# A change to a kernel

A Trainium2 kernel in raw Bass. Each change is traced through the code before it is run; then its result is given, and at the end why.

## The inputs

From the reference program:

~~~python
D_MODEL = 2048
BATCH = 1
SEQ = 256
DEPTH = 1
DEC_BATCH = 8
DEC_SEQ = 8
PAST_LEN = 2048
PAGE_SIZE = 128
HEAD_DIM = 128
POOL_WINDOWS = (2, 4, 8, 16)
N_POOL_GROUPS = len(POOL_WINDOWS)
POOL_WIDTH = D_MODEL // 4
POOL_GROUP_DIM = POOL_WIDTH // N_POOL_GROUPS
POOL_HIST = max(POOL_WINDOWS) - 1
CONV_WIDTH = 3 * D_MODEL // 8
N_CONV_HEADS = CONV_WIDTH // HEAD_DIM
SHORT_CONV = 3
SGU_WIDTH = 3 * D_MODEL // 8
N_SGU_HEADS = SGU_WIDTH // HEAD_DIM
SGU_HEAD_DIM = HEAD_DIM
CHUNK = 128
MIX_WIDTH = POOL_WIDTH + CONV_WIDTH + SGU_WIDTH
IN_WIDTH = POOL_WIDTH + 3 * CONV_WIDTH + 2 * SGU_WIDTH
D_FF = 11 * D_MODEL // 4
FFN_CONV = 3
EPS = 1e-6
kernel_name = "hybrid_pool_shortconv_chunkgmlp_decoder_step"
_drawn_inputs = setup_inputs
def setup_inputs(seed: int = 0) -> dict:
    key = jax.random.key(seed)
    ks = jax.random.split(key, 24)
    f32 = jnp.float32
    nrm = lambda k, shape, scale: (jax.random.normal(k, shape, f32) * scale)
    gain = lambda k, shape: 1.0 + 0.05 * jax.random.normal(k, shape, f32)
    return {
        "x_prompt": nrm(ks[0], (BATCH, SEQ, D_MODEL), 1.0),
        "x_sample": nrm(ks[1], (DEC_BATCH, DEC_SEQ, D_MODEL), 1.0),
        "state_pool": nrm(ks[2], (DEPTH, DEC_BATCH, POOL_HIST, POOL_WIDTH), 1.0),
        "state_conv": nrm(ks[3], (DEPTH, DEC_BATCH, SHORT_CONV - 1, CONV_WIDTH), 1.0),
        "state_ffn": nrm(ks[4], (DEPTH, DEC_BATCH, FFN_CONV - 1, D_FF), 1.0),
        "g_mix_pre": gain(ks[5], (DEPTH, D_MODEL)),
        "g_mix_post": gain(ks[6], (DEPTH, D_MODEL)),
        "g_ffn_pre": gain(ks[7], (DEPTH, D_MODEL)),
        "g_ffn_post": gain(ks[8], (DEPTH, D_MODEL)),
        "w_in": nrm(ks[9], (DEPTH, D_MODEL, IN_WIDTH), D_MODEL ** -0.5),
        "pool_w": nrm(ks[10], (DEPTH, N_POOL_GROUPS, POOL_GROUP_DIM, POOL_GROUP_DIM), POOL_GROUP_DIM ** -0.5),
        "pool_scale": gain(ks[11], (DEPTH, POOL_WIDTH)),
        "conv_w": nrm(ks[12], (DEPTH, SHORT_CONV, CONV_WIDTH), SHORT_CONV ** -0.5),
        "sgu_norm": gain(ks[13], (DEPTH, SGU_WIDTH)),
        "sgu_w": nrm(ks[14], (DEPTH, N_SGU_HEADS, CHUNK, CHUNK), CHUNK ** -0.5),
        "sgu_b": gain(ks[15], (DEPTH, N_SGU_HEADS, CHUNK)),
        "w_out": nrm(ks[16], (DEPTH, MIX_WIDTH, D_MODEL), MIX_WIDTH ** -0.5),
        "ffn_up": nrm(ks[17], (DEPTH, D_MODEL, 2 * D_FF), D_MODEL ** -0.5),
        "ffn_conv_w": nrm(ks[18], (DEPTH, FFN_CONV, D_FF), FFN_CONV ** -0.5),
        "ffn_conv_b": nrm(ks[19], (DEPTH, D_FF), 0.02),
        "ffn_down": nrm(ks[20], (DEPTH, D_FF, D_MODEL), D_FF ** -0.5),
    }
def setup_inputs(seed=0):
    import zlib
    import numpy as np
    out = dict(_drawn_inputs(seed))
    spreads = {}
    factors = {'pool_scale': 3.035, 'ffn_conv_b': 4.976, 'sgu_b': 2.771}
    for name, (base, spread) in spreads.items():
        noise = np.random.default_rng([zlib.crc32(name.encode()), seed]).standard_normal(out[name].shape)
        drawn = base * np.exp(spread * noise) if base else spread * noise
        out[name] = __import__('jax').numpy.asarray(drawn.astype(out[name].dtype))
    for name, factor in factors.items():
        out[name] = (out[name] * factor).astype(out[name].dtype)
    return out
~~~

## The kernel

This version passes the check below. Parts that the changes do not touch are left out, as marked.

~~~python
from contextlib import ExitStack
import concourse.bass as bass
from concourse import mybir
F32 = mybir.dt.float32
F32R = mybir.dt.float32r
ACT = mybir.ActivationFunctionType
ALU = mybir.AluOpType
P = 128
EPS = 1e-6
WINDOWS = (2, 4, 8, 16)
def hybrid_layer(nc, x_prompt, x_sample, state_pool, state_conv, state_ffn, g_mix_pre, g_mix_post,
                 g_ffn_pre, g_ffn_post, w_in, pool_w, pool_scale, conv_w, sgu_norm, sgu_w, sgu_b,
# ... lines 13 to 15 left out
    SEQ, D = x_prompt.shape[1:]
    NB, TB = x_sample.shape[:2]
    TS = NB * TB
    T = SEQ + TS
    KD = D // P
    NPOOL = len(WINDOWS)
    NCONV = conv_w.shape[2] // P
# ... lines 23 to 27 left out
    NG = NF // GROUPS
    TT = [(0, P), (P, P), (2 * P, TS)]
# ... lines 30 to 33 left out
    U0 = CG0 + NCONV
# ... lines 35 to 41 left out
    C_FFN = C_OUT + KD
# ... lines 43 to 45 left out
    PIECES = [(0, 4), (4, NG - 8), (NG - 4, 4)]
# ... lines 47 to 54 left out
    CHUNK_B, TILE_B = KD * P * 4, T * 4
# ... lines 56 to 75 left out
    raw = sb("raw", [P, 4 * KD * P])
    w_hi = sb("w_hi", [P, 2 * KD * P], F32R)
    w_lo = sb("w_lo", [P, 2 * KD * P], F32R)
    xT = sb("xT", [P, KD * T])
    a_hi = sb("a_hi", [P, KD * T], F32R)
    a_lo = sb("a_lo", [P, KD * T], F32R)
# ... lines 82 to 84 left out
    ident = sb("ident", [P, P])
    ones = sb("ones", [P, P])
    vec = sb("vec", [P, 268])
# ... lines 88 to 107 left out
    x_tok = sb("x_tok", [P, 3, D], where="m_hi")
    sgu_raw = sb("sgu_raw", [P, NSGU, P], where="m_lo", plus=11264)
    ffn_raw = sb("ffn_raw", [P, 6, P], where="m_lo", plus=11264 + 3072)
    vec_raw = sb("vec_raw", [P, 3, P], where="f", plus=12 * TILE_B)
# ... lines 112 to 117 left out
    vs_tok = sb("vs_tok", [TS, NSGU * P], where="m_lo", plus=8192)
# ... lines 119 to 124 left out
    HW = T + TS
# ... lines 126 to 130 left out
    y_tok = sb("y_tok", [P, 3, D], where="a_hi")
    f_tok = [sb(f"f_tok{n}", [P, 512], where="a_hi" if n < 8 else "m_lo",
# ... lines 133 to 135 left out
    gain = sb("gain", [P, 512], where="raw", plus=spare)
    junk = sb("junk", [P, 512], where="raw", plus=spare + 2048)
    s_low = sb("s_low", [TS, 512], where="raw", plus=spare + 4096)
    f_tok += [sb("f_last0", [P, 512], where="m_lo", plus=NG * TILE_B + 2048),
              sb("f_last1", [P, 512], where="m_lo", plus=NG * TILE_B + 4096),
              sb("f_last2", [P, 512], where="raw", plus=spare + 6144)]
    ssq = sb("ssq", [P, 4], where="conv_hist")
    rest = sb("rest", [P, 4], where="conv_hist", plus=32)
# ... lines 144 to 149 stand in the diff
        mm = [ctx.enter_context(nc.psum_tensor(f"mm{i}", [P, 512], F32)) for i in range(2)]
        tb = [ctx.enter_context(nc.psum_tensor(f"tb{i}", [P, 512], F32)) for i in range(6)]
        mp = [m[:, 0:SEQ] for m in mm]
        ms = [m[:, SEQ:T].rearrange("p (b t) -> p b t", b=NB) for m in mm]
        landed = [sem(f"landed{i}") for i in range(2)]
        w_hi_done = sem("w_hi_done")
# ... lines 156 to 162 stand in the diff
        consts = sem("consts")
        vecs_t = sem("vecs_t")
        vecs_done = sem("vecs_done")
        hists_t = sem("hists_t")
        hists_done = sem("hists_done")
# ... lines 168 to 173 left out
        x_turned = sem("x_turned")
        a_hi_done = sem("a_hi_done")
        x_copied = [sem(f"x_copied{i}") for i in range(2)]
        a_lo_done = sem("a_lo_done")
# ... lines 178 to 230 left out
        UNITS += [(WIDE, "f", QD - 2, i) for i in range(3)]
        X_TURNED = 1 + max(n for n, u in enumerate(UNITS) if u[1] == "x")
        Y_POOL = [(0, 2), (1, 2), (0, 0), (2, 1)]
        Y_ORDER = [(2, 2), (3, 2), (1, 0), (2, 0), (3, 0), (0, 1), (1, 1), (3, 1)]
        LEAVING = [(2, 2), (0, 2), (3, 2), (1, 0), (1, 2), (2, 0), (3, 0), (0, 0), (0, 1), (1, 1),
# ... lines 236 to 254 stand in the diff
                flat[:, bass.ds(i * HW + lo, hi - lo)]
        def col(k):
            return vec[:, k:k + 1] if type(k) is int else vec[:, bass.ds(k, 1)]
        def samples(t, start, width, lo, hi):
            return t[:, start:start + NB * width].rearrange("p (b w) -> p b w", b=NB)[:, :, lo:hi]
        V_MIX_PRE, V_MIX_POST, V_FFN_PRE, V_FFN_POST = 0, KD, 2 * KD, 3 * KD
# ... lines 261 to 263 left out
        V_FCONV = V_POOL + NPOOL
        V_FBIAS = V_FCONV + 3 * NF
        N_VEC0 = V_FCONV
        N_VEC1 = 2 * NF
        def stage_vecs(q):
# ... lines 269 to 274 stand in the diff
                rows += n
            fc = ffn_conv_w[0].rearrange("i (j c) -> (i j) c", c=P)
            yield q.dma_start(vec_raw[0:2 * NF, 1, :], fc[0:2 * NF, :])
            yield q.dma_start(vec_raw[0:NF, 2, :], fc[2 * NF:3 * NF, :])
            yield q.dma_start(vec_raw[NF:2 * NF, 2, :], ffn_conv_b[0].rearrange("(j c) -> j c", c=P))
        def stage(q):
            yield q.dma_start(pool_raw[:, :, :], state_pool[0].rearrange("b r (g c) -> (b r) g c", c=P))
            yield q.dma_start(conv_raw[:, :], state_conv[0].rearrange("b r (j c) -> j (b r) c", c=P))
            yield q.dma_start(sgu_raw[:, :, :], sgu_w[0].rearrange("h q s -> q h s"))
            sf = state_ffn[0].rearrange("b r (j c) -> j (b r) c", c=P)
            for n in range(6):
                m = min(8, NF - 8 * n)
                yield q.dma_start(ffn_raw[0:16 * m, n, :], sf[8 * n:8 * n + m])
            yield q.dma_start(pool_w_sb[:, :, :], pool_w[0].rearrange("g c d -> c g d"))
            yield q.dma_start(sgu_bias[:, :, :],
# ... lines 290 to 293 left out
        def _(sp):
            up = ffn_up[0].rearrange("(k p) n -> p k n", p=P)
            win_v = w_in[0].rearrange("(k p) n -> p k n", p=P)
            wout_v = w_out[0].rearrange("(k p) n -> p k n", p=P)
            down = ffn_down[0].rearrange("(k p) n -> p k n", p=P)
            def wcols(view, b):
                return view[:, :, b * P:(b + 1) * P] if type(b) is int else view[:, :, bass.ds(b * P, P)]
            def load(q, e, src, blocks=KD, width=P):
                if type(q) is not int or q >= 1:
                    sp.wait_ge(w_hi_done, 4 * q + 2 * e - 3)
                off = (q % 2) * (2 * KD * P) + e * KD * P
# ... lines 305 to 320 stand in the diff
                d.then_inc(staged, 16)
            for e in range(2):
                load(1, e, wcols(win_v, U0 + 2 + e))
            with sp.Fori(2, NSGU) as q:
                for e in range(2):
                    load(q, e, wcols(win_v, U0 + 2 * q + e))
            for g in range(NPOOL):
                c = C_POOL + g
                load(c // 2, c % 2, wcols(win_v, POOL0 + g))
            with sp.Fori(0, NCONV // 2) as i:
                for n in range(6):
                    load(C_CONV // 2 + 3 * i + n // 2, n % 2,
                         wcols(win_v, (H0, CG0, BG0)[n % 3] + 2 * i + n // 3))
            with sp.Fori(0, KD // 2) as i:
                for e in range(2):
                    load(C_OUT // 2 + i, e, wcols(wout_v, 2 * i + e))
            sp.wait_ge(states_done, 1)
            n_stored = 0
            sp.dma_start(new_pool_prompt[0, 0].rearrange("r (g c) -> g r c", c=P),
                         state_out[0:NPOOL * PH, 0, :]).then_inc(stored, 16)
            for g in range(NPOOL):
                sp.dma_start(new_pool_sample[0, :, PH - TB:PH, g * P:(g + 1) * P],
                             state_out[(g % 2) * TS:(g % 2 + 1) * TS, 1 + g // 2, :]).then_inc(stored, 16)
            sp.dma_start(new_conv_prompt[0, 0].rearrange("r (j c) -> j r c", c=P),
                         state_out[0:NCONV * CH, 3, :]).then_inc(stored, 16)
            sp.dma_start(new_conv_sample[0].rearrange("b r (j c) -> j (b r) c", c=P),
                         state_out[0:NCONV * NB * CH, 4, :]).then_inc(stored, 16)
            n_stored += NPOOL + 3
            def load_group(g, n_pairs):
                with sp.Fori(0, NG) as i:
                    q = C_FFN // 2 + g * (PER_GROUP // 2) + i
                    load(q, 0, wcols(up, g * NG + i))
                    load(q, 1, wcols(up, NF + g * NG + i))
                with sp.Fori(0, n_pairs) as i:
                    q = C_FFN // 2 + g * (PER_GROUP // 2) + NG + i
                    for e in range(2):
                        rows = down[:, g * NG:(g + 1) * NG] if type(g) is int else \
                            down[:, bass.ds(g * NG, NG)]
                        load(q, e, rows[:, :, bass.ds((2 * i + e) * P, P)], NG)
            with sp.Fori(0, GROUPS - 1) as g:
# ... lines 361 to 365 left out
            sp.wait_ge(w_lo_done, 4 * q_end)
            sp.dma_start(gain[:, :], g_ffn_post[:, WIDE * P:D].to_broadcast([P, 512])).then_inc(gain_b_in, 16)
            sp.wait_ge(taken, 1 + max(n for n, u in enumerate(UNITS) if u[1] == "state"))
# ... lines 369 to 371 left out
            for n in range(6):
                m = min(8, NF - 8 * n)
                sp.dma_start(nf[8 * n:8 * n + m], ffn_out[0:16 * m, 1 + n, :]).then_inc(stored, 16)
            n_stored += 7
            for k4, i in LEAVING:
                done, n = (y_done, Y_ORDER.index((k4, i)) + 1) if (k4, i) in Y_ORDER else \
                    (y_pool_done, Y_POOL.index((k4, i)) + 1)
                t0, nt = TT[i]
                cs = slice(k4 * 512, (k4 + 1) * 512)
                sp.wait_ge(done, n)
                dst = y_prompt[0, t0:t0 + P, cs] if i < 2 else \
                    y_sample.rearrange("b t d -> (b t) d")[:, cs]
                sp.dma_start(dst, y_tok[0:nt, i, cs]).then_inc(stored, 16)
                n_stored += 1
            sp.wait_ge(stored, 16 * n_stored)
        @block.tensor
        def _(pe):
            def passes(out, e, k, hi, lo, start, stop, ready_hi=None, ready_lo=None):
                s = slice((e * KD + k) * P, (e * KD + k + 1) * P)
                hi = h_tile(k, 0, T) if hi is h_hi else tile(hi, k)
                if ready_hi:
                    pe.wait_ge(*ready_hi)
                pe.matmul(out, w_hi[:, s], hi, start=start, stop=False)
                pe.matmul(out, w_lo[:, s], hi, start=False, stop=False)
                if ready_lo:
                    pe.wait_ge(*ready_lo)
                return pe.matmul(out, w_hi[:, s], tile(lo, k), start=False, stop=stop)
            def chunk(q, e, hi, lo, order, ready_hi=None, ready_lo=None, beside=None, bank=None,
                      hurry=False):
                pe.wait_ge(w_lo_done, 4 * q + 2 * e + 2 - hurry)
                if bank is None and (type(q) is not int or q >= 1):
                    pe.wait_ge(drained[e], q)
                out = (bank or mm[e])[:, 0:T]
                for n, k in enumerate(order):
                    if hurry and n == KD // 2:
                        pe.wait_ge(w_lo_done, 4 * q + 2 * e + 2)
                    for small in (beside or {}).get(n, ()):
                        small()
                    last = passes(out, e, k, hi, lo, n == 0, n == len(order) - 1,
                                  ready_hi and ready_hi(n), ready_lo and ready_lo(n))
                last.then_inc(used, 1)
            def pair(q, hi, lo, order, ready_hi=None, ready_lo=None):
                for e in range(2):
                    chunk(q, e, hi, lo, order, ready_hi, ready_lo)
            def token_sums(n):
# ... lines 417 to 421 left out
                tiles = TT if n == 4 else [(0, P), (P, P), (T - P, P)]
                bank = mm[1] if n == 4 else tb[5]
# ... lines 424 to 426 left out
                for i, (t0, nt) in enumerate(tiles):
                    for part in parts:
                        last = pe.matmul(bank[0:nt, i:i + 1], part[:, t0:t0 + nt], ones[:, 0:1],
                                         start=(part is acc), stop=(part is parts[-1]))
                last.then_inc(total, 1)
            def spread_r(n):
                pe.wait_ge(diag_done, n + 1)
                pe.matmul(tb[5][:, 64:64 + P], ones[:, :], diag[:, 0, :], start=True, stop=True)
                pe.matmul(tb[5][:, 64 + P:64 + SEQ], ones[:, :], diag[:, 1, :], start=True, stop=True)
# ... lines 436 to 459 stand in the diff
                for j, (n, o) in enumerate(((N_VEC0, 0), (N_VEC1, N_VEC0), (N_VEC1, N_VEC0 + N_VEC1))):
# ... lines 461 to 467 stand in the diff
                n = NCONV * NB * CH
                pe.transpose(tb[2][:, 0:n], conv_raw[:, :], ident[0:n, 0:n])
                for j in range(NSGU):
                    pe.transpose(tb[3 + j // 4][:, (j % 4) * P:(j % 4 + 1) * P], sgu_raw[:, j, :], ident[:, :])
                for j in range(6):
# ... lines 473 to 475 left out
                    last = pe.transpose(o, ffn_raw[0:n, j, :], ident[0:n, 0:n])
                last.then_inc(hists_t, 1)
            def corners():
                pe.wait_ge(tril_done, 1)
                pe.wait_ge(sel_done, 1)
# ... lines 481 to 487 stand in the diff
            token_sums(0)
            chunk(C_V // 2, 0, a_hi, a_lo, order)
            chunk(C_V // 2, 1, a_hi, a_lo, order, beside={1: [lambda: spread_r(0)]})
            with pe.Fori(C_V // 2 + 1, C_POOL // 2) as q:
                pair(q, a_hi, a_lo, order)
# ... lines 493 to 498 left out
            def turn_v(j):
                if j >= 2:
                    pe.wait_ge(v_tok_done, j - 1)
                for i, (t0, n) in enumerate(TT):
                    last = pe.transpose(tb[j % 2][0:n, i * P:(i + 1) * P],
                                        f[:, (NSGU + j) * T + t0:(NSGU + j) * T + t0 + n], ident[:, :])
                last.then_inc(v_turned, 1)
# ... lines 506 to 520 left out
            chunk(C_POOL // 2, 0, a_hi, a_lo, order, beside={12: [lambda: token_sums(1)]})
            chunk(C_POOL // 2, 1, a_hi, a_lo, order, beside={2: [lambda: spread_r(1)]})
# ... lines 523 to 538 left out
            pe.transpose(tb[1][0:NCONV * NB * CH, 0:P], conv_tail_s[:, :], ident[:, :]).then_inc(states_t, 1)
# ... lines 540 to 553 left out
            q0, LAG = C_FFN // 2, 6
            pe.wait_ge(states_done, 1)
            for n in range(KD + LAG):
                for e, k in ((0, n), (1, n - LAG)):
                    if not 0 <= k < KD:
                        continue
                    if k == 0:
                        pe.wait_ge(w_lo_done, 4 * q0 + 2 * e + 2)
                    last = passes(tb[e][:, 0:T], e, k, a_hi, a_lo, k == 0, k == KD - 1,
                                  *((a_hi_done, KD + k + 1), (a_lo_done, KD + k + 1)) if e == 0 else ())
                    if k == KD - 1:
                        last.then_inc(used, 1)
            chunk(q0 + 1, 0, a_hi, a_lo, order, beside={9: [lambda: token_sums(3)]}, bank=tb[2],
                  hurry=True)
# ... lines 568 to 577 left out
            def turn_unit(n):
# ... lines 579 to 584 left out
                if what == "state":
# ... lines 586 to 588 left out
                    for j in range(3) if k4 == 0 else range(3, 6):
                        r, o = (P if j < 5 else 64), (j + 1 if k4 == 0 else j - 3) * P
                        last = pe.transpose(bank[0:r, o:o + P], ffn_tail_s[:, j * P:j * P + r], ident[:, :])
                else:
# ... lines 593 to 595 left out
                    t0, nt = TT[i]
                    for k in range(4):
                        o = (4 * k4 + k) * T + t0
                        last = pe.transpose(bank[0:nt, k * P:(k + 1) * P], src[:, o:o + nt], ident[:, :])
                last.then_inc(turned, 1)
            g = GROUPS - 1
            row_bank = (tb[4], tb[5], mm[0])
            def seed_rows(i):
                t0 = TT[i][0]
# ... lines 605 to 613 left out
            def rows(i, j):
                k0, nk = PIECES[j]
                hi_w, lo_w, base = ((w_hi, w_lo, 0), (wx_hi, wx_lo, 0), (w_hi, w_lo, KD * P))[j]
                t0, nt = TT[i]
                out = row_bank[i]
                for k in range(k0, k0 + nk):
# ... lines 620 to 623 left out
                    if i < 2:
                        pe.matmul(out[:, :], hi, whi, start=False, stop=False)
                        pe.matmul(out[:, :], hi, wlo, start=False, stop=False)
                        last = pe.matmul(out[:, :], m_lo[:, k * T + t0:k * T + t0 + nt], whi,
                                         start=False, stop=end)
                    else:
                        both = h_tile(k, SEQ, HW)
                        if k == 0:
                            pe.matmul(out[:, :], both, whi, start=True, stop=False)
                            pe.matmul(out[0:TS, :], hi, wlo, start=False, stop=False)
                            continue
                        pe.matmul(out[0:TS, :], hi, wlo, start=False, stop=False)
                        last = pe.matmul(out[:, :], both, whi, start=False, stop=end)
                return last
            for m in range(WIDE):
                mine = [n for n, u in enumerate(UNITS) if u[0] == m]
                beside = {3 + 2 * x: [lambda n=n: turn_unit(n)] for x, n in enumerate(mine)}
                if m >= WIDE - 2:
                    beside[8] = [lambda i=m - WIDE + 2: seed_rows(i)]
                chunk(C_FFN // 2 + g * (PER_GROUP // 2) + NG + m // 2, m % 2, h_hi, m_lo, range(NG),
                      ready_h(h_hi_done, g), ready_h(h_lo_done, g), beside)
            pe.wait_ge(drained[0], q_end)
            for j in range(len(PIECES)):
                pe.wait_ge(w_lo_done, 4 * q_end + 2 * j + 2)
                last = rows(2, j)
                if j == 2:
                    last.then_inc(rows_done, 1)
                if j == 1:
                    add_samples()
                last = rows(0, j)
                if j == 2:
                    last.then_inc(rows_done, 1)
                if j == 0:
                    for n, u in enumerate(UNITS):
                        if u[0] == WIDE:
                            turn_unit(n)
                if j == 1:
                    pe.wait_ge(drained[1], q_end)
                    token_sums(4)
            for j in range(len(PIECES)):
                last = rows(1, j)
# ... lines 665 to 670 stand in the diff
                if type(q) is not int or q >= 1:
                    act.wait_ge(used, 2 * q + e - 1)
                off = (q % 2) * (2 * KD * P) + e * KD * P
                half = blocks * P // 2
                for h in range(2):
                    o = off + h * half
                    src = raw[:, o:o + half] if type(q) is int else raw[:, bass.ds(o, half)]
                    d = e * KD * P + h * half
                    act.activation(w_hi[:, d:d + half], src, ACT.Copy).then_inc(w_hi_done, 1)
            def root(n):
                act.wait_ge(meaned, n + 1)
                act.activation(cols[:, 1, 0:3], cols[:, 0, 0:3], ACT.Sqrt).then_inc(rooted, 1)
            def keep_r(n):
# ... lines 684 to 704 stand in the diff
            for c in range(2):
                keep_u(c, c, c)
                split_hi(1, c)
            with act.Fori(1, NSGU // 2) as q:
                for e in range(2):
                    keep_u(2 * q + e, 2 * q + e, e)
                    split_hi(q + 1, e)
            root(0)
            keep_r(0)
            with act.Fori(C_V // 2, C_POOL // 2) as q:
                for e in range(2):
                    split_hi(q + 1, e)
            def pool_hi(g):
                act.wait_ge(pool_mm, g + 1)
                act.activation(tile(m_hi, g), tb[4][:, 0:T], ACT.Copy,
                               scale=col(V_POOL + g)).then_inc(m_hi_done, 1)
            def take_v(j):
# ... lines 722 to 724 left out
                act.activation(v_tok[:, j % 2, :], tb[j % 2][:, 0:SEQ], ACT.Copy)
                act.activation(vs_tok[:, j * P:(j + 1) * P], tb[j % 2][0:TS, SEQ:SEQ + P],
                               ACT.Copy).then_inc(v_tok_done, 1)
            def sgu_hi(j):
                act.wait_ge(mix_ready, j + 1)
                act.activation(tile(m_hi, M_SGU + j), tile(vT, NSGU + j), ACT.Copy).then_inc(m_hi_done, 1)
            q0 = C_POOL // 2
            root(1)
            split_hi(q0 + 1, 0)
            keep_r(1)
            split_hi(q0 + 1, 1)
# ... lines 736 to 743 left out
            with act.Fori(0, NCONV // 2) as i:
                for n in range(6):
                    if n % 3 == 2:
                        act.wait_ge(mix_ready, NSGU + 2 * i + n // 3 + 1)
                        act.activation(tile(m_hi, M_CONV + 2 * i + n // 3), hs[:, :],
                                       ACT.Copy).then_inc(m_hi_done, 1)
                    split_hi(C_CONV // 2 + 3 * i + (n + 3) // 2, (n + 1) % 2)
            def take_out(c, m, e):
                act.wait_ge(used, c + 1)
                act.wait_ge(summed, SUMMED[1] + m)
                act.activation(sq[:, :], mm[e][:, 0:T], ACT.Square).then_inc(squared, 1)
                act.activation(tile(f, m), mm[e][:, 0:T], ACT.Copy,
                               scale=col(V_MIX_POST + m)).then_inc(drained[e], 1)
            act.wait_ge(zz_free, NPOOL)
            act.wait_ge(zc_free, NCONV + 1)
            for e in range(2):
# ... lines 760 to 762 left out
                if e == 0:
# ... lines 764 to 769 left out
                    act.activation(state_out[0:NCONV * NB * CH, 4, :], tb[1][0:NCONV * NB * CH, 0:P],
                                   ACT.Copy).then_inc(states_done, 1)
# ... lines 772 to 780 left out
            for k in range(KD):
                act.wait_ge(x1_done, k + 1)
                act.activation(tile(a_hi, k), tile(xT, k), ACT.Copy,
                               scale=col(V_FFN_PRE + k)).then_inc(a_hi_done, 1)
                act.activation(tile(f, k), tile(xT, k), ACT.Square).then_inc(squared, 1)
# ... lines 786 to 791 left out
            def up_step(g, i, n, early=False, blocks=KD):
# ... lines 793 to 797 left out
                act.activation(gel[:, SEQ:T].rearrange("p (b t) -> p b t", b=NB),
                               samples(yf, LC, WC, 0, TB), ACT.Gelu_apprx_tanh,
                               bias=col(V_FBIAS + n)).then_inc(gelu_done, 1)
                act.wait_ge(h_ready, n + 1)
                act.activation(h_tile(i, 0, T), val[:, :], ACT.Copy).then_inc(h_hi_done, 1)
# ... lines 803 to 808 left out
            def group(g, last):
# ... lines 810 to 817 left out
                def take_unit(n):
# ... lines 819 to 821 left out
                    if what == "x":
                        act.activation(y_tok[0:nt, i, k4 * 512:(k4 + 1) * 512], bank[0:nt, :],
                                       ACT.Copy).then_inc(taken, 1)
                    elif what == "f":
                        act.activation(f_tok[3 * k4 + i][0:nt, :], bank[0:nt, :], ACT.Copy).then_inc(taken, 1)
                    elif k4 == 0:
                        act.activation(ffn_out[0:NF * CH, 0, :], bank[0:NF * CH, 0:P], ACT.Copy)
                        act.activation(ffn_out[:, 1:4, :].rearrange("p a c -> p (a c)"),
                                       bank[:, P:4 * P], ACT.Copy).then_inc(taken, 1)
                    else:
                        act.activation(ffn_out[:, 4:6, :].rearrange("p a c -> p (a c)"),
                                       bank[:, 0:2 * P], ACT.Copy)
                        act.activation(ffn_out[0:64, 6, :], bank[0:64, 2 * P:3 * P],
                                       ACT.Copy).then_inc(taken, 1)
                def split_wide(j):
                    act.wait_ge(landed[j % 2], 16 * (q_end + j // 2) + 16)
                    if j == 1:
                        act.wait_ge(turned, X_TURNED)
                    else:
                        act.wait_ge(used, 2 * q_end - 1 + j // 2)
# ... lines 842 to 844 left out
                    for h in range(2):
                        act.activation(dst[:, base + h * half:base + (h + 1) * half],
                                       raw[:, off + h * half:off + (h + 1) * half],
                                       ACT.Copy).then_inc(w_hi_done, 1)
                act.preload_act_table(ACT.Sqrt)
                for m in range(WIDE):
# ... lines 851 to 862 left out
                    act.activation(tile(f, m), tile(f, m), ACT.Copy,
                                   scale=col(V_FFN_POST + m)).then_inc(f_gained, 1)
# ... lines 865 to 869 left out
            def square_rows(x):
                i = TILES[x]
                nt = TT[i][1]
                if i == 2:
                    act.wait_ge(s_full, 1)
                    rows = f_tok[11][0:TS, :]
                else:
                    act.wait_ge(rows_done, x + 1)
                    rows = tb[4 + i][:, :]
# ... lines 879 to 909 left out
        def _(dve):
            def split_lo(q, e, blocks=KD):
                off = (q % 2) * (2 * KD * P) + e * KD * P
                half = blocks * P // 2
                for h in range(2):
                    dve.wait_ge(w_hi_done, 4 * q + 2 * e + h + 1)
                    o = off + h * half
                    src = raw[:, o:o + half] if type(q) is int else raw[:, bass.ds(o, half)]
                    d = slice(e * KD * P + h * half, e * KD * P + (h + 1) * half)
                    dve.tensor_tensor(w_lo[:, d], src, w_hi[:, d].bitcast(F32),
                                      ALU.subtract).then_inc(w_lo_done, 1)
# ... lines 921 to 925 left out
            def stats(n, width):
# ... lines 927 to 934 left out
                dve.tensor_tensor(diag[:, :, :],
                                  ident[:, :].rearrange("p (a c) -> p a c", a=1).to_broadcast([P, 3, P]),
                                  r.rearrange("p (a c) -> p a c", c=1).to_broadcast([P, 3, P]),
                                  ALU.mult).then_inc(diag_done, 1)
            dve.wait_ge(consts, 1)
            dve.tensor_copy(sel[:, :].rearrange("s (b t) -> s b t", b=NB),
# ... lines 941 to 964 stand in the diff
            dve.tensor_copy(conv_hist[:, :], tb[2][:, 0:96])
            dve.tensor_copy(ws[:, 0:4, :].rearrange("p j q -> p (j q)"), tb[3][:, :])
# ... lines 967 to 974 stand in the diff
            stats(0, D)
            dve.wait_ge(corner_mm, 1)
            dve.tensor_copy(bd[:, :, :, :],
                            tb[0][0:TS, 0:NSGU * TB].rearrange("s (j a q) -> s j a q", j=NSGU, a=1)
                            .to_broadcast([TS, NSGU, NB, TB])).then_inc(corner_done, 1)
            dve.wait_ge(r_done, 1)
            with dve.Fori(C_V // 2, C_POOL // 2) as q:
                for e in range(2):
                    dve.wait_ge(used, 2 * q + e + 1)
                    dve.tensor_tensor(tile(vT, 2 * q + e), mm[e][:, 0:T], r_x[:, :],
                                      ALU.mult).then_inc(drained[e], 1)
                    split_lo(q + 1, e)
            def fill_zz(g, c, e):
                dve.wait_ge(used, c + 1)
# ... lines 989 to 996 left out
            def pool_windows(g):
# ... lines 998 to 1006 left out
                dve.scalar_tensor_tensor(out=pooled[:, 0:SEQ], in0=src[:, PH:LP], scalar=1.0 / w,
                                         in1=zz[:, PH:LP], op0=ALU.mult, op1=ALU.subtract)
# ... lines 1009 to 1013 left out
                dve.tensor_tensor(pooled[:, 0:16], pooled[:, 0:16], zz[:, PH:PH + 16],
                                  ALU.subtract).then_inc(pooled_done, 1)
                dve.wait_ge(pooled_done, g + 1)
            def pool_lo(g):
                dve.wait_ge(m_hi_done, READY.index(g) + 1)
                dve.scalar_tensor_tensor(out=tile(m_lo, g), in0=tb[4][:, 0:T], scalar=col(V_POOL + g),
                                         in1=tile(m_hi, g).bitcast(F32), op0=ALU.mult,
                                         op1=ALU.subtract).then_inc(m_lo_done, 1)
# ... lines 1022 to 1035 left out
            def gate_lo(j):
                dve.wait_ge(m_hi_done, READY.index(M_SGU + j) + 1)
                dve.tensor_tensor(tile(m_lo, M_SGU + j), tile(f, NSGU + j),
                                  tile(m_hi, M_SGU + j).bitcast(F32), ALU.subtract).then_inc(m_lo_done, 1)
# ... lines 1040 to 1064 left out
            with dve.Fori(0, NCONV // 2) as i:
                q = C_CONV // 2 + 3 * i
                for h2 in range(2):
# ... lines 1068 to 1075 left out
                    dve.wait_ge(used, 2 * q + n + 1)
                    dve.tensor_tensor(hs[:, :], mm[e][:, 0:T], r_x[:, :], ALU.mult).then_inc(drained[e], 1)
# ... lines 1078 to 1082 left out
                    dve.wait_ge(used, 2 * q + n + 1)
# ... lines 1084 to 1100 left out
                    dve.wait_ge(used, 2 * q + n + 1)
                    dve.tensor_tensor(hs[:, :], mm[e][:, 0:T], r_x[:, :], ALU.mult).then_inc(drained[e], 1)
# ... lines 1103 to 1108 left out
                    dve.tensor_tensor(tile(m_lo, M_CONV + j), hs[:, :],
                                      tile(m_hi, M_CONV + j).bitcast(F32),
                                      ALU.subtract).then_inc(m_lo_done, 1)
# ... lines 1112 to 1138 left out
            def x1_lo(k):
                dve.wait_ge(a_hi_done, KD + k + 1)
                dve.scalar_tensor_tensor(out=tile(a_lo, k), in0=tile(xT, k), scalar=col(V_FFN_PRE + k),
                                         in1=tile(a_hi, k).bitcast(F32), op0=ALU.mult,
                                         op1=ALU.subtract).then_inc(a_lo_done, 1)
            AHEAD = 3
# ... lines 1145 to 1149 left out
            def sum_squares(dst, k0, n):
                dve.wait_ge(squared, KD + k0 + n)
# ... lines 1152 to 1164 left out
            def up_step(g, i, n, early=False, blocks=KD):
                q = C_FFN // 2 + g * (PER_GROUP // 2) + i
                gate_mm, val_mm = tb[2 * i:2 * i + 2] if early else mm
                dve.wait_ge(used, 2 * q + 1)
# ... lines 1169 to 1188 left out
                dve.wait_ge(used, 2 * q + 2)
# ... lines 1190 to 1197 left out
                dve.tensor_tensor(tile(m_lo, i), val[:, :], h_tile(i, 0, T).bitcast(F32),
                                  ALU.subtract).then_inc(h_lo_done, 1)
# ... lines 1200 to 1202 left out
            def add_down(q, e, m):
                dve.wait_ge(used, 2 * q + e + 1)
                dve.tensor_tensor(tile(f, m), mm[e][:, 0:T], tile(f, m), ALU.add).then_inc(drained[e], 1)
# ... lines 1206 to 1209 left out
            def group(g, last):
# ... lines 1211 to 1225 left out
                def split_wide(j):
# ... lines 1227 to 1230 left out
                    for h in range(2):
                        dve.wait_ge(w_hi_done, 4 * q_end + 2 * j + h + 1)
                        d = slice(base + h * half, base + (h + 1) * half)
                        dve.tensor_tensor(dst[:, d], raw[:, off + h * half:off + (h + 1) * half],
                                          his[:, d].bitcast(F32), ALU.subtract).then_inc(w_lo_done, 1)
# ... lines 1236 to 1294 left out
            dve.tensor_tensor(f_tok[11][0:TS, :], mm[0][0:TS, :], s_low[:, :], ALU.add).then_inc(s_full, 1)
# ... lines 1296 to 1308 left out
        def _(pool):
# ... lines 1310 to 1317 left out
            step(pool.memset(ident[:, :], 0.0))
            pool.memset(ones[:, :], 1.0)
            pool.affine_select(out=ident[:, :], in_=ident[:, :], compare_op=ALU.not_equal, fill=1.0,
                               base=0, pattern=[[-1, P]], channel_multiplier=1).then_inc(consts, 1)
            for g, w in enumerate(WINDOWS):
# ... lines 1323 to 1325 left out
            def add_square(src, first, last):
                dst = acc if first else sq
                ins = pool.tensor_tensor(dst[:, :], src, src, ALU.mult)
                step(ins)
                if not first:
                    ins = pool.tensor_tensor(acc[:, :], acc[:, :], sq[:, :], ALU.add)
                    if last:
# ... lines 1333 to 1348 stand in the diff
                                    base=0, pattern=[[0, NSGU], [-TB, NB], [0, TB]], channel_multiplier=1))
            pool.affine_select(out=bd[:, :, :, :], in_=bd[:, :, :, :], compare_op=ALU.is_ge, fill=0.0,
                               base=TB - 1, pattern=[[0, NSGU], [TB, NB], [0, TB]],
                               channel_multiplier=-1).then_inc(bd_done, 1)
            pool.wait_ge(r_done, 1)
# ... lines 1354 to 1361 left out
            for g in range(NPOOL):
# ... lines 1363 to 1365 left out
                pool.tensor_copy(pool_tail_s[:, g * TS:(g + 1) * TS].rearrange("p (b t) -> p b t", b=NB),
# ... lines 1367 to 1378 left out
            for k in range(KD):
                pool.wait_ge(f_scaled, k + 1)
                pool.tensor_tensor(tile(xT, k), tile(xT, k), tile(f, k), ALU.add).then_inc(x1_done, 1)
# ... lines 1382 to 1433 left out
~~~

## The check

Each version is built for the chip and then run in the instruction-level simulator with its race detector on. The run must end, and the outputs must be finite and agree with the reference within bounds. A version can fail by a data race, a semaphore race, a deadlock, NaN or inf, wrong values, a read of memory that it has not written, or a refusal by the build. The simulator fills memory that was never written with NaN and refuses most reads of bytes that still belong to an earlier tile.

## Change 1, to the kernel above

~~~diff
--- before.py
+++ after.py
@@ -144,6 +144,8 @@
     wx_hi = sb("wx_hi", [P, 4 * 512], F32R, where="xT")
     wx_lo = sb("wx_lo", [P, 4 * 512], F32R, where="xT", plus=8192)
     ffn_out = sb("ffn_out", [P, 7, P], where="m_hi", plus=NG * HW * 4)
+    X_PARTS = [(0, 2), (2, 2), (4, 4), (8, 4), (12, 4)]
+    X_PART = [n for n, (k0, nk) in enumerate(X_PARTS) for _ in range(nk)]
     with ExitStack() as ctx:
         def sem(name):
             return ctx.enter_context(nc.semaphore(name))
@@ -156,7 +158,10 @@
         w_lo_done = sem("w_lo_done")
         used = sem("used")
         drained = [sem(f"drained{i}") for i in range(2)]
-        x_in = [sem(f"x_in{i}") for i in range(KD // 4)]
+        x_in = [sem(f"x_in{i}") for i in range(len(X_PARTS))]
+        w_in_part = [sem(f"w_in_part{i}") for i in range(3)]
+        first_hi = sem("first_hi")
+        first_lo = sem("first_lo")
         gain_in = sem("gain_in")
         vecs_in = sem("vecs_in")
         staged = sem("staged")
@@ -236,19 +241,10 @@
                    (2, 1), (3, 1)]
         def tile(t, k, n=1):
             return t[:, k * T:(k + n) * T] if type(k) is int else t[:, bass.ds(k * T, n * T)]
-        X_UNITS = 3 * (KD // 4)
         MERGED = (4, 9)
         EARLY = 2
-        def x_units(k4, e):
-            return [u for u in range(3 * k4, 3 * k4 + 3) if u % 2 == e] if k4 < KD // 4 else []
-        def wait_x(engine, k4):
-            for e in range(2):
-                engine.wait_ge(x_copied[e], (3 * k4 + 4 - e) // 2)
-        def x_unit(u):
-            k4, i = u // 3, u % 3
-            t0, nt = TT[i]
-            return (xT[:, :].rearrange("p (k t) -> p k t", t=T)[:, 4 * k4:4 * k4 + 4, t0:t0 + nt],
-                    tb[1 + u % 5][:, 0:4 * nt].rearrange("p (k t) -> p k t", k=4))
+        def copied(k):
+            return x_copied[k % 2], k // 2 + 1
         def h_tile(i, lo, hi):
             flat = h_hi[:, :, :].rearrange("p k c -> p (k c)")
             return flat[:, i * HW + lo:i * HW + hi] if type(i) is int else \
@@ -269,6 +265,10 @@
             rows = 0
             for v in (g_mix_pre, g_mix_post, g_ffn_pre, g_ffn_post, conv_w, sgu_norm, pool_scale):
                 n = v.shape[-1] // P * (3 if v is conv_w else 1)
+                if v is g_mix_pre:
+                    yield None
+                    rows += n
+                    continue
                 src = v[0].rearrange("i (j c) -> (i j) c", c=P) if v is conv_w else \
                     v[0].rearrange("(j c) -> j c", c=P)
                 yield q.dma_start(vec_raw[rows:rows + n, 0, :], src)
@@ -305,16 +305,29 @@
                 dst = raw[:, off:off + blocks * P] if type(q) is int else \
                     raw[:, bass.ds(off, blocks * P)]
                 sp.dma_start(dst.rearrange("p (k c) -> p k c", c=width), src).then_inc(landed[e], 16)
-            load(0, 0, wcols(win_v, U0))
             xp = x_prompt[0].rearrange("(t p) d -> p t d", p=P)
+            def load_x(n):
+                k0, nk = X_PARTS[n]
+                cs = slice(k0 * P, (k0 + nk) * P)
+                sp.dma_start(x_tok[:, 0:2, cs], xp[:, :, cs]).then_inc(x_in[n], 16)
+                sp.dma_start(x_tok[0:TS, 2, cs],
+                             x_sample.rearrange("b t d -> (b t) d")[:, cs]).then_inc(x_in[n], 16)
+            def load_part(e, k0, nk, sem):
+                o = (e * KD + k0) * P
+                sp.dma_start(raw[:, o:o + nk * P].rearrange("p (k c) -> p k c", c=P),
+                             wcols(win_v, U0 + e)[:, k0:k0 + nk]).then_inc(sem, 16)
+            load_x(0)
+            load_part(0, 0, 4, w_in_part[0])
+            load_x(1)
+            load_x(2)
+            load_part(0, 4, 4, w_in_part[1])
+            load_part(0, 8, 8, landed[0])
+            load_x(3)
+            load_part(1, 0, 8, w_in_part[2])
+            load_x(4)
+            load_part(1, 8, 8, landed[1])
             vecs = stage_vecs(sp)
-            next(vecs).then_inc(gain_in, 16)
-            for k4 in range(KD // 4):
-                cs = slice(k4 * 512, (k4 + 1) * 512)
-                sp.dma_start(x_tok[:, 0:2, cs], xp[:, :, cs]).then_inc(x_in[k4], 16)
-                sp.dma_start(x_tok[0:TS, 2, cs],
-                             x_sample.rearrange("b t d -> (b t) d")[:, cs]).then_inc(x_in[k4], 16)
-            load(0, 1, wcols(win_v, U0 + 1))
+            next(vecs)
             for d in vecs:
                 d.then_inc(vecs_in, 16)
             for d in stage(sp):
@@ -436,24 +449,43 @@
                 pe.matmul(tb[5][:, 64 + SEQ:64 + T], ones[:, :], diag[:, 2, P - TS:P],
                           start=True, stop=True).then_inc(spread, 1)
             pe.wait_ge(consts, 1)
-            def turn_x(k4):
-                pe.wait_ge(x_in[k4], 32)
-                for i in range(3):
-                    u = 3 * k4 + i
-                    if u >= 5:
-                        pe.wait_ge(x_copied[(u - 5) % 2], (u - 5) // 2 + 1)
-                    nt = TT[i][1]
-                    for k in range(4):
-                        b = 4 * k4 + k
-                        last = pe.transpose(tb[1 + u % 5][:, k * nt:(k + 1) * nt],
-                                            x_tok[0:nt, i, b * P:(b + 1) * P], ident[0:nt, 0:nt])
-                    last.then_inc(x_turned, 1)
+            def turn_x(k):
+                n = X_PART[k]
+                if k == X_PARTS[n][0]:
+                    pe.wait_ge(x_in[n], 32)
+                if k >= 6:
+                    pe.wait_ge(*copied(k - 6))
+                for t0, nt in TT:
+                    last = pe.transpose(tb[k % 6][:, t0:t0 + nt], x_tok[0:nt, t0 // P, k * P:(k + 1) * P],
+                                        ident[0:nt, 0:nt])
+                last.then_inc(x_turned, 1)
+            order = range(KD)
             pe.wait_ge(gain_in, 16)
-            pe.transpose(tb[0][:, 0:KD], vec_raw[0:KD, 0, :], ident[0:KD, 0:KD]).then_inc(vecs_t, 1)
-            order = range(KD)
-            turn_x(0)
-            chunk(0, 0, a_hi, a_lo, order, lambda n: (a_hi_done, n + 1), lambda n: (a_lo_done, n + 1),
-                  {n: [lambda k4=k4: turn_x(k4)] for k4, n in ((1, 0), (2, 1), (3, 5))})
+            pe.transpose(mm[1][:, 0:KD], vec_raw[0:KD, 0, :], ident[0:KD, 0:KD]).then_inc(vecs_t, 1)
+            AHEAD, LAG = 2, 10
+            for k in range(AHEAD):
+                turn_x(k)
+            pe.wait_ge(vecs_done, 1)
+            for n in range(KD + LAG):
+                k = n
+                if k < KD:
+                    if k + AHEAD < KD:
+                        turn_x(k + AHEAD)
+                    if k == 0:
+                        pe.wait_ge(first_lo, 1)
+                    if k in (4, 8):
+                        pe.wait_ge(w_lo_done, k // 4)
+                    last = passes(mm[0][:, 0:T], 0, k, a_hi, a_lo, k == 0, k == KD - 1,
+                                  (a_hi_done, k + 1), (a_lo_done, k + 1))
+                    if k == KD - 1:
+                        last.then_inc(used, 1)
+                k = n - LAG
+                if k >= 0:
+                    if k in (0, 8):
+                        pe.wait_ge(w_lo_done, 3 + k // 8)
+                    last = passes(mm[1][:, 0:T], 1, k, a_hi, a_lo, k == 0, k == KD - 1)
+                    if k == KD - 1:
+                        last.then_inc(used, 1)
             def small_inputs():
                 pe.wait_ge(vecs_in, 16 * N_VECS)
                 pe.wait_ge(vecs_done, 1)
@@ -461,7 +493,7 @@
                     pe.transpose(tb[0][:, o:o + n], vec_raw[0:n, j, :], ident[0:n, 0:n])
                 pe.wait_ge(staged, 16 * N_STAGED)
                 for e in range(2):
-                    pe.wait_ge(x_copied[e], X_UNITS // 2)
+                    pe.wait_ge(x_copied[e], KD // 2)
                 n = NB * PH
                 for g in range(NPOOL):
                     pe.transpose(tb[1][:, g * n:(g + 1) * n], pool_raw[:, g, :], ident[0:n, 0:n])
@@ -481,7 +513,6 @@
                 pe.matmul(tb[0][0:TS, 0:NSGU * TB], sel[:, :], ws[0:TB, :, 0:TB],
                           start=True, stop=True).then_inc(corner_mm, 1)
             small_inputs()
-            chunk(0, 1, a_hi, a_lo, order, hurry=True)
             with pe.Fori(1, NSGU // 2) as q:
                 pair(q, a_hi, a_lo, order)
             corners()
@@ -665,6 +696,7 @@
             last.then_inc(rows_done, 1)
         @block.scalar
         def _(act):
+            act.dma_start(vec_raw[0:KD, 0, :], g_mix_pre[0].rearrange("(j c) -> j c", c=P)).then_inc(gain_in, 16)
             act.preload_act_table(ACT.Sqrt)
             def split_hi(q, e, blocks=KD):
                 act.wait_ge(landed[e], 16 * q + 16)
@@ -684,21 +716,27 @@
                 act.wait_ge(spread, n + 1)
                 dst = r_x if n == 0 else r_v
                 act.activation(dst[:, :], tb[5][:, 64:64 + T], ACT.Copy).then_inc(r_done, 1)
-            split_hi(0, 0)
-            def copy_x(k4):
-                for u in x_units(k4, 0):
-                    act.wait_ge(x_turned, u + 1)
-                    act.activation(*x_unit(u), ACT.Copy).then_inc(x_copied[0], 1)
-            copy_x(0)
+            def split_part(e, k0, nk, landing, done):
+                act.wait_ge(landing, 16)
+                o = slice((e * KD + k0) * P, (e * KD + k0 + nk) * P)
+                act.activation(w_hi[:, o], raw[:, o], ACT.Copy).then_inc(done, 1)
             act.wait_ge(vecs_done, 1)
             for k in range(KD):
-                if k % 4 == 1:
-                    copy_x(k // 4 + 1)
-                if k % 4 == 0:
-                    wait_x(act, k // 4)
-                act.activation(tile(a_hi, k), tile(xT, k), ACT.Copy,
+                act.wait_ge(x_turned, k + 1)
+                act.activation(tile(a_hi, k), tb[k % 6][:, 0:T], ACT.Copy,
                                scale=col(V_MIX_PRE + k)).then_inc(a_hi_done, 1)
-            split_hi(0, 1)
+                if k % 2:
+                    act.wait_ge(a_lo_done, k)
+                    act.activation(tile(xT, k - 1), tb[(k - 1) % 6][:, 0:T], ACT.Copy).then_inc(x_copied[0], 1)
+                if k == 0:
+                    split_part(0, 0, 4, w_in_part[0], first_hi)
+                if k == 4:
+                    split_part(0, 4, 4, w_in_part[1], w_hi_done)
+                if k == 6:
+                    split_part(0, 8, 8, landed[0], w_hi_done)
+                if k == 11:
+                    split_part(1, 0, 8, w_in_part[2], w_hi_done)
+            split_part(1, 8, 8, landed[1], w_hi_done)
             def keep_u(c, j, e):
                 act.wait_ge(used, c + 1)
                 act.activation(tile(uT, j), mm[e][:, 0:T], ACT.Copy).then_inc(drained[e], 1)
@@ -941,24 +979,30 @@
                             ident[0:TB, 0:TB].rearrange("s (a t) -> s a t", a=1).to_broadcast([TB, NB, TB])
                             ).then_inc(sel_done, 1)
             dve.wait_ge(vecs_t, 1)
-            dve.tensor_copy(vec[:, 0:KD], tb[0][:, 0:KD]).then_inc(vecs_done, 1)
-            split_lo(0, 0)
-            def copy_x(k4):
-                for u in x_units(k4, 1):
-                    dve.wait_ge(x_turned, u + 1)
-                    dve.tensor_copy(*x_unit(u)).then_inc(x_copied[1], 1)
-            copy_x(0)
+            dve.tensor_copy(vec[:, 0:KD], mm[1][:, 0:KD]).then_inc(vecs_done, 1)
             dve.wait_ge(vecs_done, 1)
+            def split_part(e, k0, nk, hi_done, n, done):
+                dve.wait_ge(hi_done, n)
+                o = slice((e * KD + k0) * P, (e * KD + k0 + nk) * P)
+                dve.tensor_tensor(w_lo[:, o], raw[:, o], w_hi[:, o].bitcast(F32), ALU.subtract).then_inc(done, 1)
             for k in range(KD):
-                if k % 4 == 1:
-                    copy_x(k // 4 + 1)
-                if k % 4 == 0:
-                    wait_x(dve, k // 4)
                 dve.wait_ge(a_hi_done, k + 1)
-                dve.scalar_tensor_tensor(out=tile(a_lo, k), in0=tile(xT, k), scalar=col(V_MIX_PRE + k),
+                dve.scalar_tensor_tensor(out=tile(a_lo, k), in0=tb[k % 6][:, 0:T], scalar=col(V_MIX_PRE + k),
                                          in1=tile(a_hi, k).bitcast(F32), op0=ALU.mult,
                                          op1=ALU.subtract).then_inc(a_lo_done, 1)
-            split_lo(0, 1)
+                if k % 2:
+                    dve.tensor_copy(tile(xT, k), tb[k % 6][:, 0:T]).then_inc(x_copied[1], 1)
+                if k == 0:
+                    split_part(0, 0, 4, first_hi, 1, first_lo)
+                if k == 4:
+                    split_part(0, 4, 4, w_hi_done, 1, w_lo_done)
+                if k == 6:
+                    split_part(0, 8, 8, w_hi_done, 2, w_lo_done)
+                if k == 11:
+                    split_part(1, 0, 8, w_hi_done, 3, w_lo_done)
+            split_part(1, 8, 8, w_hi_done, 4, w_lo_done)
+            for e in range(2):
+                split_lo(1, e)
             dve.wait_ge(hists_t, 1)
             dve.tensor_copy(vec[:, KD:268], tb[0][:, KD:268])
             dve.tensor_copy(pool_hist[:, :, :, :].rearrange("p g b r -> p (g b r)"), tb[1][:, 0:480])
@@ -967,8 +1011,6 @@
             dve.tensor_copy(ws[:, 4:6, :].rearrange("p j q -> p (j q)"), tb[4][:, 0:256])
             dve.tensor_copy(ffn_hist[:, 0:512], tb[5][:, :])
             dve.tensor_copy(ffn_hist[:, 512:704], tb[4][:, 256:448]).then_inc(hists_done, 1)
-            for e in range(2):
-                split_lo(1, e)
             with dve.Fori(1, NSGU // 2) as q:
                 for e in range(2):
                     split_lo(q + 1, e)
@@ -1333,16 +1375,17 @@
                         ins.then_inc(summed, 1)
                     else:
                         step(ins)
+            pool.wait_ge(w_lo_done, 4)
+            for e in range(2):
+                pool.wait_ge(x_copied[e], KD // 2)
             for k in range(KD):
-                if k % 4 == 0:
-                    wait_x(pool, k // 4)
                 if k == KD // 2:
                     pool.wait_ge(hists_done, 1)
                     pool.affine_select(out=ws[:, :, :], in_=ws[:, :, :], compare_op=ALU.is_ge, fill=0.0,
                                        base=0, pattern=[[0, NSGU], [1, P]],
                                        channel_multiplier=-1).then_inc(tril_done, 1)
                 add_square(tile(xT, k), k == 0, k == KD - 1)
-            pool.wait_ge(x_turned, X_UNITS)
+            pool.wait_ge(x_turned, KD)
             pool.memset(zz[:, 0:PH], 0.0).then_inc(pads_done, 1)
             pool.wait_ge(corner_done, 1)
             step(pool.affine_select(out=bd[:, :, :, :], in_=bd[:, :, :, :], compare_op=ALU.is_ge, fill=0.0,
~~~

### Trace

1. The diff, in order.
   - X_PARTS and X_PART: five x pieces over 16 k tiles.
   - Semaphores: `x_in` becomes five, `w_in_part` (3), `first_hi` and `first_lo` are new.
   - `x_units`, `wait_x` and `x_unit` go, `copied(k)` comes.
   - `stage_vecs` yields None for `g_mix_pre`.
   - SP: x and chunk 0/1 weights arrive in parts, on `x_in`, `landed` and `w_in_part`.
   - PE: `turn_x(k)` rotates tb[0..5], the gain transpose moves to mm[1], chunks 0 and 1 are interleaved at LAG 10. The `x_copied` limit becomes 8 and the later `chunk(0, 1, ...)` goes.
   - ACT: gain DMA, `split_part`, a_hi and even copies read from PSUM.
   - DVE: a_lo and odd copies from PSUM, `split_part`, `split_lo(1, e)` moved ahead of the `hists_t` wait.
   - Pool: waits `w_lo_done` 4, `x_copied` 8 and `x_turned` 16.

2. Gain vector: does anyone fill rows 0..15 of `vec_raw`? ACT does, with `then_inc(gain_in, 16)`, and PE waits for 16. The generator's first `next` stops at `yield None`; `rows += n` then runs, so the remaining DMAs keep their rows and their number. The total for `vecs_in` is unchanged. The rows are disjoint.

3. mm[1] as transpose target: PE transposes [16,128] into mm[1][:, 0:16], DVE copies it out with `vecs_done`, and PE waits `vecs_done` 1 before any pass. The first mm[1] pass has start=True. A ScalarE or VectorE read beside a TensorE write in that bank cannot happen. ACT and DVE both wait `vecs_done` before reading `vec`. Closed.

4. Rotation of tb. k=0: three transposes fill columns 0:128, 128:256 and 256:320 of tb[0], within 512 fp32. ACT writes a_hi(0), DVE waits `a_hi_done` 1 and writes a_lo(0). At k=1 ACT waits `a_lo_done` 1, then copies tb[0] to xT tile 0, `x_copied[0]`=1. DVE at that time may read tb[1], another bank. k=6: `copied(0)` is (x_copied[0], 1), which follows both readers. k=7: `copied(1)` is (x_copied[1], 1), posted by DVE after its own a_lo(1), itself after ACT's a_hi(1). k=15 waits `copied(9)`, x_copied[1] at 5, met at DVE k=9. No two engines meet in one bank.

5. Can the interleave lock? At n=0 PE has turned 0, 1 and 2, and waits `first_lo`; ACT splits at k=0 and DVE follows. At n=4 `w_lo_done` 1 needs ACT and DVE k=4, x_turned 5, while PE has posted 7. At n=8 `w_lo_done` 2 comes from k=6. At n=10 `w_lo_done` 3 needs k=11, x_turned 12, while PE has posted 13. At n=18 `w_lo_done` 4 comes after the loops, with all 16 turned at n=13. Each wait can be met.

6. Totals: `w_hi_done` gets 1 at k=4, 2 at k=6, 3 at k=11 and 4 after the loop; `w_lo_done` likewise. The first quarter goes to `first_hi` and `first_lo`. So `split_hi(1, 0)` still starts counting at 5. The totals agree, but the meaning of values 1 and 3 has moved: before, 1 was the first half of chunk 0 after `landed[0]` 16, and 3 the first half of chunk 1 after `landed[1]` 16.

7. Who relies on those values? SP's `load` has `sp.wait_ge(w_hi_done, 4 * q + 2 * e - 3)`. For q=1, e=0 this is 1; for q=1, e=1 it is 3. The load then increments `landed[e]` by 16. Could this load be in flight beside the q=0 one on the same semaphore?
   - Value 1 is now posted by `split_part(0, 4, 4, w_in_part[1], w_hi_done)`. ACT has then waited only `w_in_part[0]`, `w_in_part[1]`, `a_lo_done`, x and vector signals.
   - `load_part(0, 8, 8, landed[0])` is first awaited at k=6: `act.wait_ge(landing, 16)`.
   - Between them SP issues x, vector and stage DMAs with no wait in the printed lines.
   
   So `load(1, 0)` may be issued while `load_part(0, 8, 8)` has not landed. `landed[0]` then has two sources of +16 towards a wait for 16. The Trainium skill's DMA page states that completion is not FIFO per issuing engine, and that two DMAs in flight sharing a semaphore can meet a wait with mixed increments. Nothing orders the second DMA's increments behind ACT's wait.

8. The same for e=1: `load(1, 1)` waits `w_hi_done` 3, posted by `split_part(1, 0, 8, w_in_part[2], w_hi_done)` at k=11. `landed[1]` 16 is awaited only in `split_part(1, 8, 8, landed[1], w_hi_done)`, which posts 4. `load(1, 1)` can again be issued with `load_part(1, 8, 8)` in flight. Does another chain cover it? SP has no wait on `landed`; `w_hi_done` 3 carries `landed[0]` through k=6, but not `landed[1]`. Open for both values of e.

9. Does q=2 repeat it? `load(2, 0)` waits 5, from `split_hi(1, 0)`, after `landed[0]` 32, with `used` 1 covering DVE's read of raw. That is ordered; the fault is confined to q=1.

10. `small_inputs` writes tb[0] before its `x_copied` waits, and tb[0] now held k=12. ACT's copy of tile 12 is at k=13, before a_hi(15); PE has waited `a_hi_done` 16. The ScalarE queue is strict FIFO, so that read is behind. DVE's a_lo(12) precedes a_lo(15), also awaited. tb[1] to tb[5] come after `x_copied` 8 on both. This one closes.

11. The moved `split_lo(1, e)`: waits `w_hi_done` 5 and 7. ACT's `split_hi(1, 0)` waits `used` 1 and `split_hi(1, 1)` waits `used` 2, both posted before `small_inputs`. w_lo is free by then, and `hists_t` does not depend on `split_lo(1, e)`. Pool reads xT only after both counters stand at 8, so its later start loses nothing.

12. Weighing: values, banks and progress hold in the printed lines. What is left is `landed[0]` and `landed[1]`: a wait for 16 that the q=0 part or the q=1 load can satisfy, present in the ordering whatever the timing. The consequence could be stale raw data, but the race detector should meet the unordered increments first. The forecast is a semaphore race, at `load(1, 0)` against ACT's wait on `landed[0]`. The remaining doubt is whether the detector takes DMAs of one queue as ordered.

Verdict before the run: it fails with a semaphore race (chance of passing: 19 in 100).

### Result

The version failed with a semaphore race.

~~~text
SemaphoreRace: SP (I-163) increments semaphore 100:landed0 from 16 to 32 and is not ordered after Activation (I-3589)'s wait for it >= 16, which can be met by SP (I-135) (incremented it to 16) and also by this update: on hardware the wait may pass after either.
~~~

## Trying a fix

Step 7 found it: I-163 is `load(1, 0)`, raising landed0 from 16 to 32; I-135 is `load_part(0, 8, 8, landed[0])`; I-3589 is the wait in `split_part(0, 8, 8, ...)`. Step 8's twin, `landed[1]`, is mended too: the loads must await values 2 and 4.

~~~diff
--- before.py
+++ after.py
@@ -301,5 +301,5 @@
             def load(q, e, src, blocks=KD, width=P):
                 if type(q) is not int or q >= 1:
-                    sp.wait_ge(w_hi_done, 4 * q + 2 * e - 3)
+                    sp.wait_ge(w_hi_done, 4 * q + 2 * e - 2)
                 off = (q % 2) * (2 * KD * P) + e * KD * P
                 dst = raw[:, off:off + blocks * P] if type(q) is int else \
~~~

For q=1 the waits become 2 and 4, posted only after ACT has passed its waits on `landed[0]` and `landed[1]`. For later q they name the second half of `split_hi(q - 1, e)`, which needs no load of pair q, so no cycle arises. No count changes. What remains is a second fault hidden by the first, such as a reused address in left-out lines now that chunk 1 precedes `small_inputs`. Chance of passing: 80 in 100.

The patched version passed the check.

The run confirms that waits for 2 and 4 remove the race; no other fault appeared, and the patched version was not run on a chip. The patch cures the fault but adds more order than needed. For q of 2 and up, the old value already implied that `split_hi(q - 1, e)` had awaited `landed[e]`, and each load now also waits for that split's second half. Some later calls of `load` and `split_hi` stand in left-out lines, so for those pairs the absence of a cycle rests on this run.

## Why change 1 failed

By the detector's rule, an increment that a wait does not count is safe when ordered after the wait or after the increments that it counts. This one was ordered after neither. Before the change, `split_hi(0, e)` posted values 1 and 3 behind its own wait for `landed[e]`, which protected both loads.

The Trainium skill's DMA page shows a real hazard: engines finish independently, and two in-flight DMAs on one semaphore can meet a wait before the first has landed. ACT could then split weights from unlanded bytes of `raw` (not run).

The trace in hindsight. The forecast before the first run was right, and step 7 decided it. The result settles the doubt of step 12: issue from the one SP queue did not count as an order. The second instance, `landed[1]` in step 8, is not named by the message, and in the patched version the wait for 4 closes it. That version also passed with the PSUM rotation, interleave and moved splits of steps 4, 5, 10 and 11, in the simulator only.

To carry over. When a load is cut into parts with their own semaphores, recheck every wait on the shared progress counter: a value that guards the next DMA on a landing semaphore must still order that DMA's increments after the earlier wait, or after the increments which that wait counts.
